# A change to a kernel

A Trainium2 kernel in Tile. Each change is traced through the code before it is run; then its result is given, and at the end why.

## The inputs

From the reference program:

~~~python
D_MODEL = 1024
BATCH = 1
SEQ = 1024
DEPTH = 2
GRID_W = 64
CTX_LEN = 256
N_MIXERS = 2
N_A = (DEPTH + N_MIXERS - 1) // N_MIXERS
N_B = DEPTH // N_MIXERS
LAST_CTX_READER = (DEPTH - 1) - ((DEPTH - 1) % N_MIXERS)
ALPHA = (2 * DEPTH) ** 0.25
BETA = (8 * DEPTH) ** -0.25
GLA_HEADS = 4
GLA_DK = D_MODEL // 2
GLA_DV = D_MODEL
GLA_DK_HEAD = GLA_DK // GLA_HEADS
GLA_DV_HEAD = GLA_DV // GLA_HEADS
GLA_RANK = 16
GLA_GATE_NORM = 16.0
GLA_CHUNK = GRID_W
GLA_Q_SCALE = GLA_DK_HEAD ** -0.5
GLA_CTX_COLS = GLA_DK + GLA_DV + 2 * GLA_RANK
GLA_IN = GLA_CTX_COLS + GLA_DK + GLA_DV
GM_WIDTH = 3 * D_MODEL
GM_GROUPS = 4
GM_CHUNK = 128
GM_ROWS_PER_CHUNK = GM_CHUNK // GRID_W
FFN_HIDDEN = -(-8 * D_MODEL // (3 * 256)) * 256
kernel_name = 'hybrid_gla_gmlp_prefix_dit'
_drawn_inputs = setup_inputs
def setup_inputs(seed: int = 0) -> dict:
    key = jax.random.key(seed)
    ks = jax.random.split(key, 24)
    D = D_MODEL
    def nrm(k, shape, s):
        return jax.random.normal(k, shape, jnp.float32) * s
    return {
        'x': nrm(ks[0], (BATCH, SEQ, D), 1.0),
        'c': nrm(ks[1], (BATCH, D), 1.0),
        'ctx': nrm(ks[2], (BATCH, CTX_LEN, D), 1.0),
        'c_ctx': nrm(ks[3], (D,), 1.0),
        'mod_w': nrm(ks[4], (DEPTH, D, 6 * D), 0.5 * D ** -0.5),
        'mod_b': nrm(ks[5], (DEPTH, 6 * D), 0.02),
        'ln_g': 1.0 + nrm(ks[6], (DEPTH, 2, D), 0.02),
        'ln_b': nrm(ks[7], (DEPTH, 2, D), 0.02),
        'gla_w_in': nrm(ks[8], (N_A, D, GLA_IN), D ** -0.5),
        'gla_w_decay': nrm(ks[9], (N_A, 2, GLA_RANK, GLA_DK), GLA_RANK ** -0.5),
        'gla_b_decay': 1.0 + nrm(ks[10], (N_A, 2, GLA_DK), 0.1),
        'gla_norm_g': 1.0 + nrm(ks[11], (N_A, GLA_DV_HEAD), 0.02),
        'gla_w_out': nrm(ks[12], (N_A, GLA_DV, D), BETA * GLA_DV ** -0.5),
        'gm_w_in': nrm(ks[13], (N_B, D, 2 * GM_WIDTH), D ** -0.5),
        'gm_ln_g': 1.0 + nrm(ks[14], (N_B, GM_WIDTH), 0.02),
        'gm_ln_b': nrm(ks[15], (N_B, GM_WIDTH), 0.02),
        'gm_w_s': nrm(ks[16], (N_B, GM_GROUPS, GM_CHUNK, GM_CHUNK), GM_CHUNK ** -0.5),
        'gm_b_s': 1.0 + nrm(ks[17], (N_B, GM_CHUNK, GM_GROUPS), 0.02),
        'gm_w_out': nrm(ks[18], (N_B, GM_WIDTH, D), BETA * GM_WIDTH ** -0.5),
        'ffn_w_gate': nrm(ks[19], (DEPTH, D, FFN_HIDDEN), D ** -0.5),
        'ffn_w_up': nrm(ks[20], (DEPTH, D, FFN_HIDDEN), D ** -0.5),
        'ffn_w_down': nrm(ks[21], (DEPTH, FFN_HIDDEN, D), BETA * FFN_HIDDEN ** -0.5),
    }
def setup_inputs(seed=0):
    import zlib
    import numpy as np
    out = dict(_drawn_inputs(seed))
    spreads = {}
    factors = {'ctx': 6.738,
     'c_ctx': 8.0,
     'mod_b': 4.215,
     'gla_w_decay': 4.64,
     'gla_b_decay': 8.0,
     'gla_norm_g': 39.487,
     'gm_ln_g': 47.88,
     'gm_ln_b': 50.073,
     'gm_b_s': 51.106}
    for name, (base, spread) in spreads.items():
        noise = np.random.default_rng([zlib.crc32(name.encode()), seed]).standard_normal(out[name].shape)
        drawn = base * np.exp(spread * noise) if base else spread * noise
        out[name] = __import__('jax').numpy.asarray(drawn.astype(out[name].dtype))
    for name, factor in factors.items():
        out[name] = (out[name] * factor).astype(out[name].dtype)
    return out
~~~

## The kernel

This version passes the check below. Parts that the changes do not touch are left out, as marked.

~~~python
import math
from contextlib import ExitStack
import concourse.bass as bass
import concourse.tile as tile
from concourse import mybir
from concourse._compat import with_exitstack
F32 = mybir.dt.float32
F32R = mybir.dt.float32r
U32 = mybir.dt.uint32
NOSYNC = mybir.DependencyInfo(mybir.DependencyClass.NoSync, mybir.DependencyReason.DATA)
AF = mybir.ActivationFunctionType
ALU = mybir.AluOpType
P = 128
D = 1024
NF = D // P
T = 1024
NT = T // P
LC = 256
NH = 4
DKH = 128
DVH = 256
RANK = 16
GATE_NORM = 16.0
CTX_COLS = 512 + 1024 + 32
HID = 2816
NHID = HID // P
GMW = 3072
NGM = GMW // P
GMG = 4
DEPTH = 2
ALPHA = (2 * DEPTH) ** 0.25
Q_SCALE = DKH ** -0.5
LN_EPS = 1e-5
RMS_EPS = 1e-6
NPOOL = 2
MID = 4
FB = 4
BG = 2
EARLY = 4
OGB = [[0, 1], [2, 3, 4], [5, 6, 7]]
# ... lines 41 to 50 left out
):
    nc = tc.nc
    V = nc.vector
    S = nc.scalar
    G = nc.gpsimd
    PSUM = bass.MemoryType.PSUM
    DRAM = bass.MemoryType.DRAM
    cp = ctx.enter_context(tc.tile_pool(name="cp", bufs=1))
    rp = ctx.enter_context(tc.tile_pool(name="rp", bufs=4))
    wp = ctx.enter_context(tc.tile_pool(name="wp", bufs=8))
    zp = ctx.enter_context(tc.tile_pool(name="zp", bufs=33))
    sp = ctx.enter_context(tc.tile_pool(name="sp", bufs=8))
    kp = ctx.enter_context(tc.tile_pool(name="kp", bufs=6))
    tpool = ctx.enter_context(tc.tile_pool(name="tp", bufs=10))
    pm = ctx.enter_context(tc.tile_pool(name="pm", bufs=4, space=PSUM))
    pa = ctx.enter_context(tc.tile_pool(name="pa", bufs=4, space=PSUM))
    dr = ctx.enter_context(tc.tile_pool(name="dr", bufs=1, space=DRAM))
    cnt = [0]
    def nm(s):
        cnt[0] += 1
        return f"{s}_{cnt[0]}"
    def R(shape=(P, D), dt=F32):
        return rp.tile(list(shape), dt, tag="r", name=nm("raw"))
    def W(shape, dt=F32R):
        return wp.tile(list(shape), dt, tag="w", name=nm("w"))
    def Z(shape=(P, D), dt=F32, name="z"):
        return zp.tile(list(shape), dt, tag="z", name=nm(name))
    def SS(shape=(P, 512), dt=F32, name="s"):
        return sp.tile(list(shape), dt, tag="s", name=nm(name))
    def KK(shape=(P, P), dt=F32, name="k"):
        return kp.tile(list(shape), dt, tag="k", name=nm(name))
    def TT(n=8, name="t"):
        return tpool.tile([P, n], F32, tag="t", name=nm(name))
    def PM(shape=(P, 512)):
        return pm.tile(list(shape), F32, tag="pm", name=nm("pm"))
    def PA(shape=(P, 512)):
        return pa.tile(list(shape), F32, tag="pa", name=nm("pa"))
    def f32(ap):
        return ap.bitcast(F32)
    def sub_lo(lo, src, hi):
        V.tensor_tensor(out=lo, in0=src, in1=f32(hi), op=ALU.subtract)
    def mm3(ps, lhs, rhs, first, last):
        nc.tensor.matmul(ps, lhsT=lhs[0], rhs=rhs[0], start=first, stop=False)
        nc.tensor.matmul(ps, lhsT=lhs[0], rhs=rhs[1], start=False, stop=False)
        nc.tensor.matmul(ps, lhsT=lhs[1], rhs=rhs[0], start=False, stop=last)
    def mmf(ps, lhsT, rhs, first=True, last=True):
        nc.tensor.matmul(ps, lhsT=lhsT, rhs=rhs, start=first, stop=last)
    cst_t = cp.tile([P, 3 * P], F32, name="cst_t")
    nc.sync.dma_start(cst_t, cst)
    ident = cst_t[:, 0:P]
    diag2 = cst_t[:, P:2 * P]
    ones = cst_t[:, 2 * P:3 * P]
    msk_t = cp.tile([P, P], U32, name="msk_t")
# ... lines 104 to 114 left out
    cols0 = cp.tile([P, 34], F32, name="cols0")
    cols1 = cp.tile([P, 80], F32, name="cols1")
    ps = PA()
    nc.tensor.transpose(ps[:, 0:34], vec0[0:34, :], ident[0:34, 0:34])
    S.activation(cols0[:, 0:16].rearrange("p (f w) -> p f w", w=2),
                 ps[:, 0:16].rearrange("p (w f) -> p f w", w=2), AF.Silu)
    V.tensor_copy(cols0[:, 16:34], ps[:, 16:34])
    ps = PA()
    nc.tensor.transpose(ps[:, 0:80], vec1[0:80, :], ident[0:80, 0:80])
    V.tensor_copy(cols1, ps[:, 0:80])
    norm_col = cols0[:, 16:18]
    def ada_acc(i, n):
# ... lines 127 to 129 left out
        for kt in range(NF):
# ... lines 131 to 133 left out
            if kt == 0:
                V.tensor_scalar(acc, raw, sc, None, op0=ALU.mult)
                V.tensor_tensor(out=acc[0:1, :], in0=acc[0:1, :], in1=brow[0:1, :], op=ALU.add)
            else:
                V.scalar_tensor_tensor(acc, raw, sc, acc, op0=ALU.mult, op1=ALU.add)
            if kt < NF - 1:
                yield
        return acc
    box = {}
    pending = []
    def background(steps):
        for _ in range(steps):
            if not pending:
                return
            try:
                next(pending[0])
            except StopIteration:
                pending.pop(0)
    def ada_col(acc, dst):
        ps = PA()
        for f in range(NF):
            mmf(ps[:, f:f + 1], acc[:, f * P:(f + 1) * P], ones[:, 0:1])
        V.tensor_copy(dst, ps[:, 0:NF])
    def ada_row(key, i, n):
        acc = yield from ada_acc(i, n)
        d = dr.tile([1, D], F32, name="row_" + key)
        for hh in range(2):
            sl = slice(hh * 512, (hh + 1) * 512)
            ps = PA()
            mmf(ps, ones, acc[:, sl])
            row = SS(name="grow")
            S.copy(row[0:1, :], ps[0:1, :])
            nc.sync.dma_start(d[:, sl], row[0:1, :])
        box[key] = d[0, :]
        yield
    def col_tile(name):
        return cp.tile([P, NF], F32, name=name)
    def next_cols(key, i, s, li, n_sh, n_sc):
        Sc, Bc = col_tile("S" + key), col_tile("B" + key)
        ada_col((yield from ada_acc(li, n_sh)), Bc)
        yield
        ada_col((yield from ada_acc(li, n_sc)), Sc)
        V.tensor_scalar(Sc, Sc, 1.0, None, op0=ALU.add)
        t = TT(name="lb")
        o = 48 + (i * 2 + s) * 8
        V.tensor_tensor(out=t[:, 0:NF], in0=cols1[:, o:o + 8], in1=Sc, op=ALU.mult)
        V.tensor_tensor(out=Bc, in0=Bc, in1=t[:, 0:NF], op=ALU.add)
        V.tensor_scalar(Sc, Sc, 1.0 / ALPHA, None, op0=ALU.mult)
        box[key] = (Sc, Bc)
        yield
    S0 = [col_tile("S0a"), col_tile("S0c")]
    B0 = [col_tile("B0a"), col_tile("B0c")]
    for n in range(2):
        rows, sums = PM(), Z((P, 2, 512), name="ada")
        for kt in range(NF):
            raw = R()
            nc.sync.dma_start(raw, mod_w[0, kt * P:(kt + 1) * P, n * D:(n + 1) * D])
            mmf(rows[0:2, :], cols0[:, 2 * kt:2 * kt + 2], raw[:, 0:512], kt == 0, kt == NF - 1)
            for cond in range(2):
                sc = cols0[:, 2 * kt + cond:2 * kt + cond + 1]
                if kt == 0:
                    V.tensor_scalar(sums[:, cond, :], raw[:, 512:1024], sc, None, op0=ALU.mult)
                else:
                    V.scalar_tensor_tensor(sums[:, cond, :], raw[:, 512:1024], sc, sums[:, cond, :],
                                           op0=ALU.mult, op1=ALU.add)
        mrow = SS(name="mrow")
        S.copy(mrow[0:2, :], rows[0:2, :])
        ps = PA((P, NF, 2))
        for f in range(4):
            nc.tensor.transpose(ps[:, f, :], mrow[0:2, f * P:(f + 1) * P], ident[0:2, 0:2])
            for cond in range(2):
                mmf(ps[:, 4 + f, cond:cond + 1], sums[:, cond, f * P:(f + 1) * P], ones[:, 0:1])
        for cond in range(2):
            V.tensor_tensor(out=(B0, S0)[n][cond], in0=ps[:, :, cond], in1=cols0[:, 18 + n * 8:26 + n * 8], op=ALU.add)
            if n == 1:
                V.tensor_scalar(S0[cond], S0[cond], 1.0, None, op0=ALU.add)
    def new_a(half):
        return [[Z((P, 2, 512), F32R, "a") for _ in range(4)] for _ in range(2)]
    def make_a(src, Sc, Bc, dst, n):
        w = n * P
        for f in range(NF):
            ps = PA((P, w))
            for t in range(n):
                nc.tensor.transpose(ps[:, t * P:(t + 1) * P], src[t][:, f * P:(f + 1) * P], ident)
            av = SS((P, w), name="av")
            S.activation(av, ps, AF.Identity, scale=Sc[:, f:f + 1], bias=Bc[:, f:f + 1])
            hi, lo = dst(f)
            V.tensor_copy(hi, av)
            sub_lo(lo, av, hi)
    A = [None, None]
    def a_dst(half):
        return lambda f: (A[half][0][f // 2][:, f % 2, :], A[half][1][f // 2][:, f % 2, :])
    def a_rhs(kt, half):
        return [A[half][p][kt // 2][:, kt % 2, :] for p in range(2)]
    def a_lhs(kt, t):
        o = (t % 4) * P
        return [A[t // 4][p][kt // 2][:, kt % 2, o:o + P] for p in range(2)]
    def a_dst2(tp):
        half, o = tp // 2, (tp % 2) * 256
        return lambda f: tuple(A[half][p][f // 2][:, f % 2, o:o + 256] for p in range(2))
    def load2(src, tp):
        ts = []
        for t in range(2):
            xt = Z(name="xt")
            nc.sync.dma_start(xt, src[0, (tp * 2 + t) * P:(tp * 2 + t + 1) * P, :])
            ts.append(xt)
        return ts
    def make_x(tp):
        if tp % 2 == 0:
            A[tp // 2] = new_a(tp // 2)
        make_a(load2(x, tp), S0[0], B0[0], a_dst2(tp), 2)
    AC = [[None] * 2 for _ in range(2)]
    def make_ctx():
        for p in range(2):
            for g in range(2):
                AC[p][g] = Z((P, 4, LC), F32R, "ac")
        make_a(load2(ctx_in, 0), S0[1], B0[1], lambda f: (AC[0][f // 4][:, f % 4, :], AC[1][f // 4][:, f % 4, :]), 2)
    def ac_rhs(kt):
        return [AC[p][kt // 4][:, kt % 4, :] for p in range(2)]
    def ac_lhs(kt, t):
        return [AC[p][kt // 4][:, kt % 4, t * P:(t + 1) * P] for p in range(2)]
    def w_col(w, c0):
        raw = R((P, NF, P))
        nc.sync.dma_start(raw, w[:, c0:c0 + P].rearrange("(k p) c -> p k c", p=P))
        hi, lo = W((P, NF, P)), W((P, NF, P))
        S.copy(hi, raw)
        sub_lo(lo, raw, hi)
        return hi, lo
    def w_blk(w, c0):
        his, los = [], []
        for g in range(2):
            raw = R((P, 4, 256))
            nc.sync.dma_start(
                raw, w[g * 512:(g + 1) * 512, c0:c0 + 256].rearrange("(k p) c -> p k c", p=P))
            hi, lo = W((P, 4, 256)), W((P, 4, 256))
            S.copy(hi, raw)
            sub_lo(lo, raw, hi)
            his.append(hi)
            los.append(lo)
        return lambda kt: [his[kt // 4][:, kt % 4, :], los[kt // 4][:, kt % 4, :]]
    def w_down(w, j, grow, after=None, early=False):
        raw = Z(name="wraw") if early else R()
        load = nc.sync.dma_start(raw, w[j * P:(j + 1) * P, :])
        if early:
            queue_after(load, after)
        G.tensor_tensor(out=raw, in0=raw, in1=grow, op=ALU.mult)
        hi, lo = Z(dt=F32R, name="wd"), Z(dt=F32R, name="wd") if early else W((P, D))
        queue_after(S.copy(hi, raw), after)
        sub_lo(lo, raw, hi)
        return hi, lo
    def queue_after(ins, after):
        if after is not None:
            tc.add_manual_dep(ins.ins, after.ins.name, NOSYNC, reason="slot order")
        return ins
    def proj_col(ps, w, rhs):
        for kt in range(NF):
            mm3(ps, [w[0][:, kt, :], w[1][:, kt, :]], rhs(kt), kt == 0, kt == NF - 1)
    def proj_tok(ps, wb, lhs):
        for kt in range(NF):
            mm3(ps, lhs(kt), wb(kt), kt == 0, kt == NF - 1)
    w_in = gla_w_in[0]
    v_d = dr.tile([T, D], F32, name="v_d")
    r_d = dr.tile([T, D], F32, name="r_d")
    pending += [next_cols("SB1", 0, 0, 0, 3, 4), ada_row("g1", 0, 2), ada_row("g2", 0, 5)]
    later = [next_cols("SB2", 0, 1, 1, 0, 1), ada_row("g3", 1, 2), next_cols("SB3", 1, 0, 1, 3, 4), ada_row("g4", 1, 5)]
    pending += later[:EARLY]
    for rb in range(NH):
        wb = w_blk(w_in, CTX_COLS + 512 + rb * 256)
        for tpair in range(NT // 2):
            if rb == 0:
                make_x(tpair)
            ps = PM((P, 2, 256))
            for q in range(2):
                proj_tok(ps[:, q, :], wb, lambda kt: a_lhs(kt, tpair * 2 + q))
            rt = SS((P, 2, 256), name="rt")
            silu_i = S.activation(rt, ps, AF.Silu)
# ... lines 310 to 314 left out
    def load_set(name, after):
        pre = S.preload_act_table_set(name)
        tc.add_manual_dep(pre.ins, after.ins.name, NOSYNC, reason="table set")
        return pre
    def after_set(ins, pre):
        tc.add_manual_dep(ins.ins, pre.ins.name, NOSYNC, reason="table set")
        return ins
    expln = load_set("natural_log_exp_and_others", silu_i)
    raw = R((P, NF, 32))
    nc.sync.dma_start(raw, w_in[:, 1536:1568].rearrange("(k p) c -> p k c", p=P))
    wa = [W((P, NF, 4, 32)), W((P, NF, 4, 32))]
    for g in range(4):
        S.copy(wa[0][:, :, g, :], raw)
        sub_lo(wa[1][:, :, g, :], raw, wa[0][:, :, g, :])
    AS = Z((P, T), F32R, "AS")
    ASC = cp.tile([P, LC], F32R, name="ASC")
    def stack(dst, ps, n):
        S.copy(dst[0:96, :], ps[0:96, :])
        V.tensor_tensor(out=dst[64:96, :], in0=ps[64:96, :], in1=f32(dst[64:96, :]), op=ALU.subtract)
        V.tensor_copy(dst[96:128, :], one_rows[96:128, 0:n])
# ... lines 335 to 337 left out
    for half in range(2):
        ps = PM()
        proj_col(ps, wa_v, lambda kt: a_rhs(kt, half))
        stack(AS[:, half * 512:(half + 1) * 512], ps, 512)
    WS = Z((P, 2, 512), F32R, "WS")
    wraw = R((P, 2, 512))
    V.memset(wraw, 0.0)
    for d in range(2):
# ... lines 346 to 348 left out
        for r0 in (96, 97):
            nc.sync.dma_start(wraw[r0:r0 + 1, d, :], gla_b_decay[0, d:d + 1, :])
    S.copy(WS, wraw)
    wlo = W((P, 2, 512))
    sub_lo(wlo, wraw, WS)
    V.tensor_copy(WS[32:64], f32(wlo[32:64]))
    V.tensor_scalar(wraw[96:128], f32(wlo[96:128]), ident[96:128, 97:98], None, op0=ALU.mult)
    V.scalar_tensor_tensor(WS[96:128], f32(WS[96:128]), ident[96:128, 96:97], wraw[96:128],
                           op0=ALU.mult, op1=ALU.add)
    raw = R()
    nc.sync.dma_start(raw, tri)
    TR = Z((P, D), F32R, "TR")
    V.tensor_copy(TR, raw)
    TF = TR[:, 0:512]
    TFK = TR[:, 382:512]
    TBB = TR[:, 640:1024]
    TBK = TR[:, 512:642]
    KQ = {}
    def qk_proj(c0, scale, key, half, ctile=None):
        tiles = KQ.setdefault(key, [None] * 4)
        for q in range(2):
            tiles[half * 2 + q] = Z((P, NH, 256), name=key)
        for h in range(NH):
            w = w_col(w_in, c0 + h * P)
            ps = PM()
            proj_col(ps, w, lambda kt: a_rhs(kt, half))
            for q in range(2):
                dst = tiles[half * 2 + q][:, h, :]
                src = ps[:, q * 256:(q + 1) * 256]
                if q:
                    S.activation(dst, src, AF.Copy, scale=scale)
                else:
                    V.tensor_scalar(dst, src, scale, None, op0=ALU.mult)
            if ctile is not None:
                ps = PM((P, LC))
                proj_col(ps, w, ac_rhs)
                S.copy(ctile[:, h, :], ps)
            yield
    def v_proj(half, with_ctx):
        for vb in range(NH):
            wb = w_blk(w_in, 512 + vb * 256)
            for tpair in range(half * 2, half * 2 + 2):
                ps = PM((P, 2, 256))
                for q in range(2):
                    proj_tok(ps[:, q, :], wb, lambda kt: a_lhs(kt, tpair * 2 + q))
                vt = SS((P, 2, 256), name="vt")
                S.copy(vt, ps)
                nc.sync.dma_start(
                    v_d[tpair * 256:(tpair + 1) * 256, vb * 256:(vb + 1) * 256].rearrange(
                        "(q p) c -> p q c", p=P), vt)
                yield
            if with_ctx:
                ps = PM((P, 2, 256))
                for q in range(2):
                    proj_tok(ps[:, q, :], wb, lambda kt: ac_lhs(kt, q))
                S.copy(VC[vb // 2][:, vb % 2], ps)
                yield
    def kq(key, t, h0, h1):
        o = (t % 2) * P
        return KQ[key][t // 2][:, h0:h1, o:o + P]
    kc = Z((P, NH, LC), name="kc")
    VC = [Z((P, 2, 2, 256), name="vc") for _ in range(2)]
    for _ in qk_proj(0, 1.0, "k", 1, kc):
        background(BG)
    ps = PM((P, LC))
    proj_col(ps, wa_v, ac_rhs)
    stack(ASC, ps, LC)
    for _ in v_proj(1, True):
        background(BG)
    def gates(d, stk, o):
        ps = PM()
        mmf(ps, stk[:, o:o + P], WS[:, d, :])
        u = SS(name="u")
        S.activation(u, ps, AF.Abs)
        after_set(S.activation(u, u, AF.Exp, scale=-1.0), expln)
        S.activation(u, u, AF.Ln, bias=1.0)
        V.scalar_tensor_tensor(u, ps, 0.0, u, op0=ALU.min, op1=ALU.subtract)
        g = Z((P, 2, 512), F32R, "g")
        S.copy(g[:, 0, :], u)
        sub_lo(g[:, 1, :], u, g[:, 0, :])
        return g
    def cums(ps, g, h, tmat):
        nc.tensor.matmul(ps, lhsT=g[:, 0, h * P:(h + 1) * P], rhs=tmat, start=True, stop=False)
        nc.tensor.matmul(ps, lhsT=g[:, 1, h * P:(h + 1) * P], rhs=tmat, start=False, stop=True)
    def kst_update(d, g, kview, vview, s_old, s_new):
        tmat, e0, dl = ((TFK, 2, 1), (TBK, 0, 128))[d]
        for hp in range(2):
            ps = PA((P, 2, 130))
            for q in range(2):
                cums(ps[:, q, :], g, hp * 2 + q, tmat)
            ek = Z((P, 1024))
            E = ek[:, 0:260].rearrange("p (q c) -> p q c", q=2)
            after_set(S.activation(E, ps, AF.Exp), expln)
            ks = ek[:, 260:516].rearrange("p (q c) -> p q c", q=2)
            V.tensor_tensor(out=ks, in0=kview(hp * 2, hp * 2 + 2), in1=E[:, :, e0:e0 + P], op=ALU.mult)
            pt = PA((P, 2, P))
            for q in range(2):
                nc.tensor.transpose(pt[:, q, :], ks[:, q, :], ident)
            kt_ = ek[:, 516:772].rearrange("p (q c) -> p q c", q=2)
            S.copy(kt_, pt)
            po = PA((P, 2, 256))
            for q in range(2):
                mmf(po[:, q, :], kt_[:, q, :], vview(hp * 2 + q))
            if s_old is None:
                V.tensor_copy(s_new[:, hp * 2:hp * 2 + 2, :], po)
            else:
                for q in range(2):
                    h = hp * 2 + q
                    V.scalar_tensor_tensor(s_new[:, h, :], s_old[:, h, :], E[:, q, dl:dl + 1],
                                           po[:, q, :], op0=ALU.mult, op1=ALU.add)
            yield
    S_ctx = [None, None]
    Sb = [None] * NT
    gb = {}
    def state():
        return Z((P, NH, 256), name="S")
    def context_chain():
        for d in (1, 0):
            st = None
            for ti in ((0, 1), (1, 0))[d]:
                g = gates(d, ASC, ti * P)
                new = state()
                yield from kst_update(
                    d, g, lambda h0, h1: kc[:, h0:h1, ti * P:(ti + 1) * P],
                    lambda h: VC[h // 2][:, h % 2, ti, :], st, new)
                st = new
            S_ctx[d] = st
        Sb[NT - 1] = S_ctx[1]
        gb[NT - 1] = gates(1, AS, (NT - 1) * P)
    def backward(ts):
        for t in ts:
            vt = Z(name="vt")
            nc.sync.dma_start(vt, v_d[t * P:(t + 1) * P, :])
            if t > 1:
                gb[t - 1] = gates(1, AS, (t - 1) * P)
            Sb[t - 1] = state()
            yield from kst_update(1, gb.pop(t), lambda h0, h1: kq("k", t, h0, h1),
                                  lambda h: vt[:, h * 256:(h + 1) * 256], Sb[t], Sb[t - 1])
    def interleave(chain, work):
        chain, work = chain_of(chain), chain_of(work)
        while True:
            a = next(chain, chain)
            b = next(work, chain)
            background(BG)
            if a is chain and b is chain:
                break
    def chain_of(gens):
        for g in gens:
            yield from g
    interleave([context_chain(), backward(range(NT - 1, 3, -1))],
               [qk_proj(CTX_COLS, Q_SCALE, "q", 1), qk_proj(0, 1.0, "k", 0), v_proj(0, False)])
    interleave([backward(range(3, 0, -1))], [qk_proj(CTX_COLS, Q_SCALE, "q", 0)])
    background(99)
    def rstd(ss, n, scale, eps, sqrt=False):
        v = TT(name="var")[:, 0:n]
        V.tensor_scalar(v, ss, scale, eps, op0=ALU.mult, op1=ALU.add)
        y = TT(name="y")[:, 0:n]
        if sqrt:
            S.activation(y, v, AF.Sqrt)
            V.reciprocal(y, y)
        else:
            S.activation(y, v, AF.Ln)
            S.activation(y, y, AF.Exp, scale=-0.5)
        w = TT(name="nw")[:, 0:n]
        V.tensor_tensor(out=w, in0=y, in1=y, op=ALU.mult)
        V.tensor_tensor(out=w, in0=w, in1=v, op=ALU.mult)
        V.tensor_scalar(w, w, -0.5, 1.5, op0=ALU.mult, op1=ALU.add)
        V.tensor_tensor(out=y, in0=y, in1=w, op=ALU.mult)
        return y
    OG = [Z(name="ogt") for _ in range(NT)]
    NS = NT * NH
    St = {0: S_ctx[0]}
    tok, heads = {}, {}
    def stage0(t):
        tk = tok[t] = {"g": [gates(0, AS, t * P), gates(1, AS, t * P)]}
        tk["v"] = R()
        nc.sync.dma_start(tk["v"], v_d[t * P:(t + 1) * P, :])
        tk["r"] = R()
        nc.sync.dma_start(tk["r"], r_d[t * P:(t + 1) * P, :])
    def stage1(n):
        t, h = divmod(n, NH)
        g = tok[t]["g"]
        pf = PM()
        cums(pf, g[0], h, TF)
        pb = PM((P, 384))
        cums(pb, g[1], h, TBB)
        E = W((P, 8, P), F32)
        S.activation(E[:, 0:4, :], pf.rearrange("p (a c) -> p a c", c=P), AF.Exp)
        S.activation(E[:, 4:7, :], pb.rearrange("p (a c) -> p a c", c=P), AF.Exp)
        qh = kq("q", t, h, h + 1)
        kh = kq("k", t, h, h + 1)
        Q = W((P, 8, P), F32)
        box["F"] = V.tensor_tensor(out=Q[:, 0:4:2, :], in0=E[:, 0:4:2, :], in1=qh.to_broadcast([P, 2, P]), op=ALU.mult)
        V.tensor_tensor(out=Q[:, 1:4:2, :], in0=E[:, 1:4:2, :], in1=kh.to_broadcast([P, 2, P]), op=ALU.mult)
        V.tensor_tensor(out=Q[:, 4:6, :], in0=E[:, 4:6, :], in1=qh.to_broadcast([P, 2, P]), op=ALU.mult)
        V.tensor_tensor(out=Q[:, 6:7, :], in0=E[:, 6:7, :], in1=kh, op=ALU.mult)
        heads[n] = {"E": E, "Q": Q}
    def stage2(n):
        hd = heads[n]
        Q = hd["Q"]
        px = PA((P, 3, P))
        mmf(px[:, 0, :], Q[:, 1, :], Q[:, 0, :])
        mmf(px[:, 1, :], Q[:, 6, :], Q[:, 5, :])
        nc.tensor.transpose(px[:, 2, :], Q[:, 3, :], ident)
        X = hd["X"] = KK(name="X")
        V.tensor_tensor(out=X, in0=px[:, 0, :], in1=diag2, op=ALU.mult)
        V.copy_predicated(X, msk_t, px[:, 1, :])
        kT = hd["kT"] = KK(name="kT")
        S.copy(kT, px[:, 2, :])
    def stage3(n):
        t, h = divmod(n, NH)
        hd, tk = heads.pop(n), tok[t]
        if h == 0:
            tk["ssq"] = TT(name="ssq")
            if t < NT - 1:
                St[t + 1] = Z((P, NH, 256), name="S")
        if h % 2 == 0:
            tk["po"] = PA((P, 2, 256))
        vt, po = tk["v"], tk["po"]
        vh = vt[:, h * 256:(h + 1) * 256]
        oh = po[:, h % 2, :]
        mmf(oh, hd["Q"][:, 2, :], St[t][:, h, :], True, False)
        mmf(oh, hd["Q"][:, 4, :], Sb[t][:, h, :], False, False)
        mmf(oh, hd["X"], vh, False, True)
        if t < NT - 1:
            pst = PA((P, 256))
            mmf(pst, hd["kT"], vh)
            V.scalar_tensor_tensor(St[t + 1][:, h, :], St[t][:, h, :], hd["E"][:, 2, P - 1:P], pst,
                                   op0=ALU.mult, op1=ALU.add)
        junk = SS((P, 256), name="junk")
        S.activation(junk, oh, AF.Square, accum_out=tk["ssq"][:, h:h + 1])
        if h % 2 == 1:
            y = rstd(tk["ssq"][:, h - 1:h + 1], 2, 1.0 / DVH, RMS_EPS)
            for q in range(2):
                hh = h - 1 + q
                V.scalar_tensor_tensor(OG[t][:, hh * 256:(hh + 1) * 256], po[:, q, :], y[:, q:q + 1],
                                       tk["r"][:, hh * 256:(hh + 1) * 256], op0=ALU.mult, op1=ALU.mult)
    def row_tile(src, scale, after=None):
        row = Z(name="row")
        if scale == 1.0:
            queue_after(nc.sync.dma_start(row, src.partition_broadcast(P)), after)
            return row
        raw = R()
        nc.sync.dma_start(raw, src.partition_broadcast(P))
        queue_after(S.activation(row, raw, AF.Copy, scale=scale), after)
        return row
    def og_weights(fs):
        return [w_down(gla_w_out[0], f, box["g1t"], None, fs[0] == 0) for f in fs]
    stage0(0)
    for n in range(NS + 2):
        if n == NS - FB:
            box["g1t"] = row_tile(box["g1"], 1.0)
            box["wd0"] = og_weights(OGB[0])
        if n % NH == 0 and n // NH + 1 < NT:
            stage0(n // NH + 1)
        if n < NS:
            stage1(n)
# ... lines 606 to 609 left out
    def down_tok(t, lhs, wds):
        res = []
        for ch in range(2):
            ps = PA()
            n = len(wds)
            for j in range(n):
                mm3(ps, lhs(j, t), [w[:, ch * 512:(ch + 1) * 512] for w in wds[j]], j == 0, j == n - 1)
            res.append(ps)
        return res
    def add_acc(acc, pss):
        for ch in range(2):
            sl = slice(ch * 512, (ch + 1) * 512)
            V.tensor_tensor(out=acc[:, sl], in0=acc[:, sl], in1=pss[ch], op=ALU.add)
    def stats_tok(acc):
        st = kp.tile([P, 2, 6], F32, tag="st", name=nm("st"))
        for ch in range(2):
            V.bn_stats(out=st[:, ch, :], in_=acc[:, ch * 512:(ch + 1) * 512])
        mv = TT(name="mv")
        V.bn_aggr(out=mv[:, 0:2], in_=st)
        return mv[:, 0:1], rstd(mv[:, 1:2], 1, 1.0, LN_EPS, True)
    TI = {"T2": (0, 0), "T1": (0, 1), "T3": (1, 0), "T4": (1, 1)}
    TB = [None, None]
    def make_t(src, Sc, Bc, half):
# ... lines 633 to 636 left out
        for f in range(4):
            bs = []
            for g in range(2):
                ff = g * 4 + f
                ps = PA()
                for t in range(4):
                    nc.tensor.transpose(ps[:, t * P:(t + 1) * P], src[t][:, ff * P:(ff + 1) * P], ident)
                bv = SS(name="bv")
                S.activation(bv, ps, AF.Identity, scale=Sc[:, ff:ff + 1], bias=Bc[:, ff:ff + 1])
# ... lines 646 to 652 left out
            def split(dst, v, e):
                S.copy(dst[0], v)
                e.tensor_tensor(out=dst[1], in0=v, in1=f32(dst[0]), op=ALU.subtract)
            fo = f % 2
# ... lines 657 to 660 left out
    def t_op(i, kt, half, p):
        b11, b2, tt = TB[half]
        if i == "B11":
            return b11[p][:, kt, :]
        if i in ("B21", "B22"):
            o = 0 if i == "B21" else 256
            return b2[p][kt // 2][:, kt % 2, o:o + 256]
        m, w = TI[i]
        return tt[p][m][kt // 2][:, w, kt % 2, :]
    PROD = [("A11", "B11", 0), ("S2", "T2", 1), ("S1", "T1", 2), ("A12", "B21", 0),
            ("S3", "T3", 1), ("S4", "B22", 2), ("A22", "T4", 1)]
    def w_ops(blk, split):
        a11, a12, a21, a22, s3 = blk
        sub, add = ALU.subtract, ALU.add
        yield split(a11)
        G.tensor_tensor(out=s3, in0=a11, in1=a21, op=sub)
        V.tensor_tensor(out=a21, in0=a21, in1=a22, op=add)
        V.tensor_tensor(out=a11, in0=a21, in1=a11, op=sub)
        yield split(a11)
        yield split(a21)
        yield split(a12)
        G.tensor_tensor(out=a12, in0=a12, in1=a11, op=sub)
        yield split(s3)
        yield split(a12)
        yield split(a22)
    def run_units(units):
        ops = list(units[0][0]())
        yield
        for n, (_, product, accs, hs, use) in enumerate(units):
            nxt = units[n + 1][0]() if n + 1 < len(units) else None
            xs = accs()
            x1, x2, x3 = xs
            r, new, spare = {}, [], []
            def piece(k, like):
                if hs is None or len(hs) == 2:
                    r[k] = [SS(name=k) for _ in like]
                else:
                    if not spare:
                        t = SS(name=k)
                        spare.extend([t[:, 256:512], t[:, 0:256]])
                    r[k] = [spare.pop()]
                return zip(r[k], like)
            for m, (_, i, x) in enumerate(PROD):
                product(xs[x], ops[m], i, m < 3)
                if m == 0:
                    for d, q in piece("p1", x1):
                        box["p1"] = S.copy(d, cut(q, hs))
                elif m == 1 or m == 4:
                    for (d, q), p in zip(piece("u2" if m == 1 else "u3", x2), r["p1"]):
                        V.tensor_tensor(out=d, in0=p, in1=cut(q, hs), op=ALU.add)
                elif m == 2:
                    for d, q in piece("e", x3):
                        S.copy(d, cut(q, hs))
                if nxt is not None:
                    new.append(next(nxt))
            ops = new
            use(xs, r)
            yield
    def cut(t, hs):
        if hs is None or len(hs) == 2:
            return t
        return t[:, hs[0] * 256:hs[0] * 256 + 256]
    def unit_col(w, c0, hs, use):
        def operands():
            raws = []
            for g in range(2):
                raw = R((P, 4, 256))
                nc.sync.dma_start(
                    raw, w[g * 512:(g + 1) * 512, c0:c0 + 256].rearrange("(k p) c -> p k c", p=P))
                raws.append(raw)
            s3 = SS((P, 4, P), name="s3")
            return w_ops((raws[0][:, :, 0:P], raws[1][:, :, 0:P], raws[0][:, :, P:256], raws[1][:, :, P:256], s3),
                         split)
        def split(src):
            op = W((P, 2, 4, P))
            S.copy(op[:, 0], src)
            sub_lo(op[:, 1], src, op[:, 0])
            return op
        def product(ps, op, i, first):
            for h in hs:
                o = ps[0][:, h * 256:(h + 1) * 256]
                for kt in range(4):
                    for n, (a, b) in enumerate(((0, 0), (0, 1), (1, 0))):
                        nc.tensor.matmul(o, lhsT=op[:, a, kt, :], rhs=t_op(i, kt, h, b),
                                         start=first and h == hs[0] and kt == 0 and n == 0, stop=kt == 3 and n == 2,
                                         skip_group_check=True)
        return operands, product, lambda: ([PM()], [PM()], [PA()]), hs, use
    def halves(t, hs, w):
        return t.rearrange("p (h w t) -> p h w t", h=len(hs), w=2)[:, :, w, :]
    def h3(t, hs):
        return cut(t, hs).rearrange("p (h t) -> p h t", t=256)
    def r3(t):
        return t.rearrange("p (h t) -> p h t", t=256)
    def act_blocks(func, ga, gb, xs, r, hs):
        S.activation(halves(ga, hs, 0), h3(xs[0][0], hs), func)
        V.tensor_tensor(out=halves(gb, hs, 0), in0=r3(r["p1"][0]), in1=h3(xs[1][0], hs), op=ALU.add)
        last = G.tensor_tensor(out=halves(gb, hs, 1), in0=r3(r["u3"][0]), in1=r3(r["e"][0]), op=ALU.add)
        V.tensor_tensor(out=halves(ga, hs, 1), in0=r3(r["u2"][0]), in1=h3(xs[2][0], hs), op=ALU.add)
        S.activation(halves(ga, hs, 1), halves(ga, hs, 1), func)
        S.activation(gb, gb, func)
        return last
    def mul_blocks(ga, gb, xs, r, hs):
        def mul(e, dst, in1):
            e.tensor_tensor(out=dst, in0=dst, in1=in1, op=ALU.mult)
        mul(V, halves(ga, hs, 0), h3(xs[0][0], hs))
        for k, x, g, w in (("p1", 1, gb, 0), ("u2", 2, ga, 1)):
            t = r[k][0]
            V.tensor_tensor(out=t, in0=t, in1=cut(xs[x][0], hs), op=ALU.add)
            mul(V, halves(g, hs, w), r3(t))
        t = r["u3"][0]
        G.tensor_tensor(out=t, in0=t, in1=r["e"][0], op=ALU.add)
        mul(G, halves(gb, hs, 1), r3(t))
    def store_rows(dst, c0, ga, gb, hs):
        sl = slice(hs[0] * 512, (hs[-1] + 1) * 512)
        nc.sync.dma_start(dst[c0:c0 + P, sl], ga)
        nc.sync.dma_start(dst[c0 + P:c0 + 2 * P, sl], gb)
    def unit_order(n):
        return [(0, [0]), (0, [1])] + [(u, [0, 1]) for u in range(1, n)]
    acc = [None] * NT
    def finish_next(i, s, key, xn_d, after):
        grow = row_tile(ln_g[i, s], ALPHA, after)
        def norm(a, t):
            mean, y = stats_tok(a)
            if t % 4 < NPOOL:
                my = TT(name="my")[:, 0:1]
                V.scalar_tensor_tensor(my, mean, -1.0, y, op0=ALU.mult, op1=ALU.mult)
                S.activation(a, a, AF.Identity, scale=y, bias=my)
                G.tensor_tensor(out=a, in0=a, in1=grow, op=ALU.mult)
            else:
                V.scalar_tensor_tensor(a, a, mean, grow, op0=ALU.subtract, op1=ALU.mult)
                S.activation(a, a, AF.Copy, scale=y)
        def finish(half):
            ts = range(half * 4, half * 4 + 4)
            make_t([acc[t] for t in ts], *box[key], half)
            for t in ts:
                nc.sync.dma_start(xn_d[t * P:(t + 1) * P, :], acc[t])
        return norm, finish
    def finish_out(after):
        grow, brow = row_tile(ln_g[1, 1], 1.0, after), row_tile(ln_b[1, 1], 1.0, after)
        def norm(a, t):
            mean, y = stats_tok(a)
            V.scalar_tensor_tensor(a, a, mean, grow, op0=ALU.subtract, op1=ALU.mult)
            V.scalar_tensor_tensor(a, a, y, brow, op0=ALU.mult, op1=ALU.add)
            nc.sync.dma_start(out[0, t * P:(t + 1) * P, :], a)
        return norm, lambda half: None
    def last_block(run, js, finish, units):
        run(js, range(4), True)
        run(js, range(4, MID), True)
        finish(0)
        next(units, None)
        run(js, range(MID, 8), True)
        next(units, None)
        finish(1)
        for _ in units:
            pass
    def residual(i, s, xn_d):
        def start(after):
            for t in range(NT):
                acc[t] = Z(name="acc")
                queue_after(nc.sync.dma_start(acc[t], xn_d[t * P:(t + 1) * P, :]), after)
            brow = row_tile(ln_b[i, s], ALPHA, after)
            return lambda t: G.tensor_tensor(out=acc[t], in0=acc[t], in1=brow, op=ALU.add)
        return start
    def out_product(n, hidden, w_out, gate, fin, after, start, units):
        grow = row_tile(gate, 1.0, after)
        hT, wds = {}, {}
        def prep(js):
            for j in js:
                wds[j] = w_down(w_out, j, grow, after=after)
                hT[j] = hidden(j, after)
        def run(js, ts, last=False):
            lhs = lambda jj, t: [hT[js[jj]][p][:, t * P:(t + 1) * P] for p in range(2)]
            for t in ts:
                add_acc(acc[t], down_tok(t, lhs, [wds[j] for j in js]))
                if last:
                    norm(acc[t], t)
        sizes = [3] * (n // 3) if n % 3 == 0 else [3] * (n // 3 - 2) + [2, 2, 3] if n % 3 == 1 else None
        blocks = [list(range(sum(sizes[:b]), sum(sizes[:b + 1]))) for b in range(len(sizes))]
        prep(blocks[0])
        offset = start(after)
        norm, finish = fin(after)
        for b in range(len(blocks) - 1):
            prep(blocks[b + 1])
            run(blocks[b], range(NT))
            if b < 2:
                for t in range(b * 4, b * 4 + 4):
                    offset(t)
        last_block(run, blocks[-1], finish, units)
    def loaded(src):
        def hidden(j, after):
            raw = R()
            nc.sync.dma_start(raw, src[j * P:(j + 1) * P, :])
            hi, lo = [Z((P, T), F32R, "hT") for _ in range(2)]
            queue_after(S.copy(hi, raw), after)
            sub_lo(lo, raw, hi)
            return hi, lo
        return hidden
# ... lines 858 to 871 left out
    xn1 = dr.tile([T, D], F32, name="xn1")
    norm, finish = finish_next(0, 0, "SB1", xn1, box["F"])
    def og_run(ops, ts, last=False):
        lhs, wds, first = ops
        for t in ts:
# ... lines 877 to 888 left out
    def og_ops(fs):
        wds = box["wd0"] if fs[0] == 0 else og_weights(fs)
        return og_lhs(fs), wds, fs[0] == 0
    def ffn_units(i, h_d, steps):
        tiles = {}
        def gate(u, hs):
            def use(xs, r):
                if len(hs) == 1:
                    tiles[u] = [SS(name="gate"), SS(name="gate")]
                else:
                    tiles[u] = [Z(name="gate"), Z(name="gate")]
                box["last"] = act_blocks(AF.Silu, *tiles[u], xs, r, hs)
            return unit_col(ffn_w_gate[i], u * 256, hs, use)
        def up(u, hs):
            def use(xs, r):
                mul_blocks(*tiles[u], xs, r, hs)
                store_rows(h_d, u * 256, *tiles[u], hs)
                background(steps)
            return unit_col(ffn_w_up[i], u * 256, hs, use)
        return run_units([k(u, hs) for u, hs in unit_order(HID // 256) for k in (gate, up)])
    def ffn_down(i, h_d, key, ln, xn_d, fin, units):
        out_product(NHID, loaded(h_d), ffn_w_down[i], box[key], fin, box["last"],
                    residual(*ln, xn_d), units)
    h0_d = dr.tile([HID, T], F32, name="h0_d")
    h1_d = dr.tile([HID, T], F32, name="h1_d")
    xn2 = dr.tile([T, D], F32, name="xn2")
    xn3 = dr.tile([T, D], F32, name="xn3")
# ... lines 916 to 924 left out
    gv_d = dr.tile([T, GMW], F32, name="gv_d")
    gu_d = dr.tile([GMW, T], F32, name="gu_d")
    NVB = GMW // 512
    gst = cp.tile([P, NT, NVB, 6], F32, name="gst")
    def unit_tok(w, c0, vb, hs):
        def load(g, o):
            raw = R((P, 4, 256))
            nc.sync.dma_start(raw, w[g * 512:(g + 1) * 512, c0 + o:c0 + o + 256].rearrange("(k p) c -> p k c", p=P))
            return raw
        def operands():
            return w_ops((load(0, 0), load(1, 0), load(0, 256), load(1, 256), Z((P, 4, 256), name="s3")), split)
        def split(src):
            hi, lo = W((P, 4, 256)), W((P, 4, 256))
            S.copy(hi, src)
            sub_lo(lo, src, hi)
            return hi, lo
        def product(ps, op, i, first):
            for hi_, h in enumerate(hs):
                for q in range(2):
                    o = ps[hi_][:, q * 256:(q + 1) * 256]
                    for kt in range(4):
                        for n, (a, b) in enumerate(((0, 0), (0, 1), (1, 0))):
                            nc.tensor.matmul(o, lhsT=t_op(i, kt, h, b)[:, q * P:(q + 1) * P], rhs=op[a][:, kt, :],
                                             start=first and q == 0 and kt == 0 and n == 0, stop=kt == 3 and n == 2,
                                             skip_group_check=True)
        nh = len(hs)
        def accs():
            return [PM() for _ in range(nh)], [PM() for _ in range(nh)], [PA() for _ in range(nh)]
# ... lines 953 to 972 left out
    mv = cp.tile([P, NT, 2], F32, name="gmv")
    gr = cp.tile([P, 2, NT], F32, name="grs")
    bs_col = cp.tile([P, GMG], F32, name="bs_col")
# ... lines 976 to 978 left out
    def v_stats():
        for t in range(NT):
            V.bn_aggr(out=mv[:, t, :], in_=gst[:, t])
        V.tensor_copy(gr[:, 0, :], rstd(mv[:, :, 1], NT, 1.0, LN_EPS, True))
        V.scalar_tensor_tensor(gr[:, 1, :], mv[:, :, 0], -1.0, gr[:, 0, :], op0=ALU.mult, op1=ALU.mult)
# ... lines 984 to 986 left out
        ps = PA((P, 3, P))
# ... lines 988 to 997 left out
    def v_load(ct):
        vh = vhs[ct] = R((P, NT, P))
        nc.sync.dma_start(vh, gv_d[:, ct * P:(ct + 1) * P].rearrange("(t p) c -> p t c", p=P))
        for t in range(NT):
            S.activation(vh[:, t, :], vh[:, t, :], AF.Identity, scale=gr[:, 0, t:t + 1], bias=gr[:, 1, t:t + 1])
# ... lines 1003 to 1007 left out
        vh = vhs.pop(ct)
# ... lines 1009 to 1035 left out
    def gm_units():
        return run_units([unit_tok(gw_in, GMW + vb * 512, vb, hs)
                          for vb, hs in [(0, [0]), (0, [1])] + [(b, [0, 1]) for b in range(1, NVB)]]
                         + [unit_u(u) for u in range(GMW // 256)])
# ... lines 1040 to 1043 left out
_INS = ['x', 'c', 'ctx', 'c_ctx', 'mod_w', 'mod_b', 'ln_g', 'ln_b', 'gla_w_in', 'gla_w_decay',
        'gla_b_decay', 'gla_norm_g', 'gla_w_out', 'gm_w_in', 'gm_ln_g', 'gm_ln_b', 'gm_w_s', 'gm_b_s',
        'gm_w_out', 'ffn_w_gate', 'ffn_w_up', 'ffn_w_down']
_OUTS = [((1, T, D), 'float32')]
# ... lines 1048 to 1054 left out
    def f(a):
        return a.astype(np.float32) / np.float32(GATE_NORM)
# ... lines 1057 to 1063 left out
def kernel(**inputs):
# ... lines 1065 to 1073 left out
    for name, a in given.items():
        a = _np.ascontiguousarray(a)
        arrays[f"in_{name}_dram"] = a
        args.append(nc.dram_tensor(f"in_{name}_dram", a.shape, _mybir.dt.from_np(a.dtype), kind="ExternalInput").ap())
    for i, (shape, dtype) in enumerate(_OUTS):
        dt = _mybir.dt.from_np(_np.dtype(dtype))
        args.append(nc.dram_tensor(f"out_{i}_dram", shape, dt, kind="ExternalOutput").ap())
# ... lines 1081 to 1085 left out
~~~

## The check

Each version is built for the chip and then run in the instruction-level simulator with its race detector on. The run must end, and the outputs must be finite and agree with the reference within bounds. A version can fail by a data race, a semaphore race, a deadlock, NaN or inf, wrong values, a read of memory that it has not written, or a refusal by the build. The simulator fills memory that was never written with NaN and refuses most reads of bytes that still belong to an earlier tile. Tile gives a tile its slot at its first write; tiles of one tag take their slots in the order in which the code first writes them, while other ready work may be reordered; a deadlock over slots is found when the kernel is built.

## Change 1, to the kernel above

~~~diff
--- before.py
+++ after.py
@@ -430,74 +430,79 @@
     def cums(ps, g, h, tmat):
         nc.tensor.matmul(ps, lhsT=g[:, 0, h * P:(h + 1) * P], rhs=tmat, start=True, stop=False)
         nc.tensor.matmul(ps, lhsT=g[:, 1, h * P:(h + 1) * P], rhs=tmat, start=False, stop=True)
-    def kst_update(d, g, kview, vview, s_old, s_new):
-        tmat, e0, dl = ((TFK, 2, 1), (TBK, 0, 128))[d]
-        for hp in range(2):
-            ps = PA((P, 2, 130))
-            for q in range(2):
-                cums(ps[:, q, :], g, hp * 2 + q, tmat)
-            ek = Z((P, 1024))
-            E = ek[:, 0:260].rearrange("p (q c) -> p q c", q=2)
-            after_set(S.activation(E, ps, AF.Exp), expln)
-            ks = ek[:, 260:516].rearrange("p (q c) -> p q c", q=2)
-            V.tensor_tensor(out=ks, in0=kview(hp * 2, hp * 2 + 2), in1=E[:, :, e0:e0 + P], op=ALU.mult)
-            pt = PA((P, 2, P))
-            for q in range(2):
-                nc.tensor.transpose(pt[:, q, :], ks[:, q, :], ident)
-            kt_ = ek[:, 516:772].rearrange("p (q c) -> p q c", q=2)
-            S.copy(kt_, pt)
-            po = PA((P, 2, 256))
-            for q in range(2):
-                mmf(po[:, q, :], kt_[:, q, :], vview(hp * 2 + q))
-            if s_old is None:
-                V.tensor_copy(s_new[:, hp * 2:hp * 2 + 2, :], po)
-            else:
+    S_ctx = [None, None]
+    Sb = [None] * NT
+    def ctx_step(d, n):
+        ti = (n, 1 - n)[d]
+        def put(new):
+            S_ctx[d] = new
+            if d == 1:
+                Sb[NT - 1] = new
+        return dict(d=d, stk=ASC, o=ti * P, old=lambda: S_ctx[d], put=put,
+                    k=lambda h0, h1: kc[:, h0:h1, ti * P:(ti + 1) * P],
+                    v=lambda: lambda h: VC[h // 2][:, h % 2, ti, :])
+    def back_step(t):
+        def put(new):
+            Sb[t - 1] = new
+        def load():
+            vt = Z(name="vt")
+            nc.sync.dma_start(vt, v_d[t * P:(t + 1) * P, :])
+            return lambda h: vt[:, h * 256:(h + 1) * 256]
+        return dict(d=1, stk=AS, o=t * P, old=lambda: Sb[t], put=put, v=load,
+                    k=lambda h0, h1: kq("k", t, h0, h1))
+    def chain(steps):
+        def decay(s):
+            s["g"] = gates(s["d"], s["stk"], s["o"])
+        def keys(s):
+            tmat, s["e0"], s["dl"] = ((TFK, 2, 1), (TBK, 0, 128))[s["d"]]
+            E = s["E"] = Z((P, 4, 256), name="E")
+            for hp in range(2):
+                ps = PA((P, 2, 130))
+                for q in range(2):
+                    cums(ps[:, q, :], s["g"], hp * 2 + q, tmat)
+                hs = slice(hp * 2, hp * 2 + 2)
+                after_set(S.activation(E[:, hs, 0:130], ps, AF.Exp), expln)
+                ks = E[:, hs, s["e0"]:s["e0"] + P]
+                V.tensor_tensor(out=ks, in0=s["k"](hp * 2, hp * 2 + 2), in1=ks, op=ALU.mult)
+            s["vh"] = s["v"]()
+        def turn(s):
+            for hp in range(2):
+                ks = s["E"][:, hp * 2:hp * 2 + 2, s["e0"]:s["e0"] + P]
+                pt = PA((P, 2, P))
+                for q in range(2):
+                    nc.tensor.transpose(pt[:, q, :], ks[:, q, :], ident)
+                S.copy(ks, pt)
+        def state(s):
+            old, new, E = s["old"](), Z((P, NH, 256), name="S"), s["E"]
+            for hp in range(2):
+                po = PA((P, 2, 256))
+                for q in range(2):
+                    mmf(po[:, q, :], E[:, hp * 2 + q, s["e0"]:s["e0"] + P], s["vh"](hp * 2 + q))
+                if old is None:
+                    V.tensor_copy(new[:, hp * 2:hp * 2 + 2, :], po)
+                    continue
                 for q in range(2):
                     h = hp * 2 + q
-                    V.scalar_tensor_tensor(s_new[:, h, :], s_old[:, h, :], E[:, q, dl:dl + 1],
+                    V.scalar_tensor_tensor(new[:, h, :], old[:, h, :], E[:, h, s["dl"]:s["dl"] + 1],
                                            po[:, q, :], op0=ALU.mult, op1=ALU.add)
+            s["put"](new)
+        for i in range(len(steps) + 3):
+            for back, stage in ((3, state), (2, turn), (1, keys), (0, decay)):
+                if 0 <= i - back < len(steps):
+                    stage(steps[i - back])
             yield
-    S_ctx = [None, None]
-    Sb = [None] * NT
-    gb = {}
-    def state():
-        return Z((P, NH, 256), name="S")
-    def context_chain():
-        for d in (1, 0):
-            st = None
-            for ti in ((0, 1), (1, 0))[d]:
-                g = gates(d, ASC, ti * P)
-                new = state()
-                yield from kst_update(
-                    d, g, lambda h0, h1: kc[:, h0:h1, ti * P:(ti + 1) * P],
-                    lambda h: VC[h // 2][:, h % 2, ti, :], st, new)
-                st = new
-            S_ctx[d] = st
-        Sb[NT - 1] = S_ctx[1]
-        gb[NT - 1] = gates(1, AS, (NT - 1) * P)
-    def backward(ts):
-        for t in ts:
-            vt = Z(name="vt")
-            nc.sync.dma_start(vt, v_d[t * P:(t + 1) * P, :])
-            if t > 1:
-                gb[t - 1] = gates(1, AS, (t - 1) * P)
-            Sb[t - 1] = state()
-            yield from kst_update(1, gb.pop(t), lambda h0, h1: kq("k", t, h0, h1),
-                                  lambda h: vt[:, h * 256:(h + 1) * 256], Sb[t], Sb[t - 1])
-    def interleave(chain, work):
-        chain, work = chain_of(chain), chain_of(work)
-        while True:
-            a = next(chain, chain)
-            b = next(work, chain)
+    steps = ([ctx_step(1, 0), ctx_step(1, 1), ctx_step(0, 0), ctx_step(0, 1)]
+             + [back_step(t) for t in range(NT - 1, 0, -1)])
+    slots = chain(steps)
+    done, item = 0, 0
+    for work in (qk_proj(CTX_COLS, Q_SCALE, "q", 1), qk_proj(0, 1.0, "k", 0), v_proj(0, False),
+                 qk_proj(CTX_COLS, Q_SCALE, "q", 0)):
+        for _ in work:
+            item += 1
+            while done < (len(steps) + 3) * item // 20:
+                next(slots, None)
+                done += 1
             background(BG)
-            if a is chain and b is chain:
-                break
-    def chain_of(gens):
-        for g in gens:
-            yield from g
-    interleave([context_chain(), backward(range(NT - 1, 3, -1))],
-               [qk_proj(CTX_COLS, Q_SCALE, "q", 1), qk_proj(0, 1.0, "k", 0), v_proj(0, False)])
-    interleave([backward(range(3, 0, -1))], [qk_proj(CTX_COLS, Q_SCALE, "q", 0)])
     background(99)
     def rstd(ss, n, scale, eps, sqrt=False):
         v = TT(name="var")[:, 0:n]
~~~

### Trace

1. The hunk in order.
   - `kst_update`, `context_chain`, `backward`, `interleave`, `chain_of`, `state` and `gb` go away.
   - `ctx_step` and `back_step` return dicts of closures over `S_ctx`, `Sb`, `kc`, `VC`, `KQ` and `v_d`.
   - `chain` runs four stages: `decay` (PM tile, one "z" g tile), `keys` (PA `[P,2,130]`, one "z" tile `E`, and for back steps one "z" tile `vt` loaded from `v_d`), `turn` (PA `[P,2,P]`) and `state` (PA `[P,2,256]`, one "z" S tile).
   - The driver counts `item` over four projections and advances `slots` by `(len(steps) + 3) * item // 20`.

2. Does the driver finish the chain? `len(steps)` is 4 + 7 = 11, so there are 14 slots, i = 0 to 13. Yields: q half 1 gives 4, k half 0 gives 4, `v_proj(0, False)` gives 4 x 2 = 8 (no `with_ctx` yield) and q half 0 gives 4, which is 20 in all. At item 20, 14*20//20 = 14, so i = 13 runs and its `state(steps[10])` writes `Sb[0]`. The constant 20 matches.

3. Are the step order and the old states right? `ti = (n, 1 - n)[d]` gives ti = 1, 0 for d = 1 and 0, 1 for d = 0, as in `((0, 1), (1, 0))[d]`. Step 0 sees `S_ctx[1]` None and takes the `tensor_copy`. Step 1 reads the state that step 0 put and sets `Sb[7]`. Step 2 sees `S_ctx[0]` None. Step 4 (t = 7) runs `state` at i = 7, after step 1 ran it at i = 4, so `Sb[7]` exists. `old` is called inside `state`, so it is not read early. `ti` and `t` are function parameters or locals per call, so no closure is bound late.

4. Does the in-place use of `E` lose the decay column? For d = 0, `e0` = 2 and `dl` = 1, so the product covers columns 2 to 129 and column 1 stays. For d = 1, `e0` = 0 and `dl` = 128, so columns 0 to 127 are overwritten and column 128 stays. `S.activation(E[:, hs, 0:130], ps, AF.Exp)` writes all of them first. The multiply reads and writes the same elements in one order, with no shifted overlap. `S.copy(ks, pt)` overwrites `ks` after both transposes have read it, an order Tile draws from the accesses. Each matmul lhsT is `[P,128]` fp32 in SBUF, and `po` is 2 x 256 fp32, exactly one 2 KiB bank. Nothing is lost here.

5. PSUM: `ps` holds 260 fp32, `pt` 256 and `po` 512, each within a bank. In `po` two single-matmul groups use disjoint columns. The second start clears written-bits, but the first group is already complete, and the Trainium skill's PSUM page says that a first matmul clears bits and not data. In `ps` each `cums` group closes before the next opens. This closes.

6. Slots of "z" (33). At item 18, i = 11. At its `state` there are `Sb[7..2]` 6, `S_ctx[0]` 1, KQ 8, AS/WS/TR 3 and A[0] 8, which is 26. In addition come E and vt for steps 8 and 9 (4) and the g of step 10 (1), giving 31. Once step 8 releases its two, `keys(10)` adds `E` and `vt`, again 31. A background accumulator may add one (`ada_acc` is partly left out), giving 32. At item 19, i = 12: 27 + 4 = 31. During q half 1 the base is 16 + 3 + kc 1 + VC 2 + KQ 4 = 26, plus g0, E0 and g1, which is 29. A cycle over slots is not visible, and the tight point still fits.

7. Who writes the k operand before `keys` reads it? For t = 7 to 4 it is `KQ["k"][3]` and `[2]`, written before the loop. For t = 3 it is `KQ["k"][1]`, written at items 5 to 8. `keys(steps[8])` is at i = 9, so it comes after 9 slots. 14*14//20 = 9 and 14*15//20 = 10, so i = 9 runs at item 15. The k half is long since written.

8. Who writes the bytes of `v_d` before `vt` reads them? `s["vh"] = s["v"]()` runs in `keys`, and `back_step` does `nc.sync.dma_start(vt, v_d[t * P:(t + 1) * P, :])`, all 1024 columns.
   - First trip: t = 7, step 4, keys at i = 5. Rows 896:1024 come from `v_proj(1, True)`, complete before the loop.
   - t = 4, step 7, keys at i = 8: rows 512:640, also complete.
   - t = 3, step 8, keys at i = 9, item 15: rows 384:512, which belong to tpair 1 of `v_proj(0, False)`.

9. How far is `v_proj(0, False)` at item 15? q takes items 1 to 4 and k takes items 5 to 8. v is then item 9 (vb 0, tpair 0), 10 (vb 0, tpair 1), 11 and 12 (vb 1), 13 and 14 (vb 2), 15 (vb 3, tpair 0), 16 (vb 3, tpair 1). The driver's `for _ in work` body runs after the yield, so at item 15 the store to `v_d[0:256, 768:1024]` is traced, but that to `v_d[256:512, 768:1024]` is not. The while loop at item 15 raises `done` from 9 to 10 and traces `keys(steps[8])` there. The load of `v_d[384:512, 0:1024]` thus includes columns 768:1024, which no earlier instruction wrote.

10. Could Tile turn the order round? Dependencies follow the traced order: the load comes first, and the later store to the same rows is a write after a read that waits for the load. So the store cannot supply the bytes on any schedule. The old code ran `backward(range(3, 0, -1))` only after the first `interleave` had exhausted `v_proj(0, False)`, and that separation is what went away.

11. Do the bytes matter? In `state(steps[8])` at i = 11, `s["vh"](3)` is `vt[:, 768:1024]`, the rhs of head 3. The sum goes into `Sb[2][:, 3, :]`, then `Sb[1]` and `Sb[0]`, which `stage3` reads for tokens 2, 1 and 0. Unwritten DRAM is NaN in the simulator, so NaN would follow if the read itself were let through.

12. The other late loads: t = 2 has keys at i = 10, item 16 (14*16//20 = 11), after vb 3, tpair 1 was traced. t = 1 has keys at i = 11, item 18, rows 128:256, complete at item 15. Only t = 3 is early, by one item.

13. Ranking. The slot count and the in-place `E` close. The load of `vt` for t = 3 is certain on every schedule and reads 128 x 256 fp32 of `v_d` that were never written. The forecast is a failure by that read, with NaN in head 3 of the backward states as the same fault seen later.

Verdict before the run: it reads memory that it has not written, or goes out of bounds (chance of passing: 3 in 100).

### Result

The version produced NaN or inf.

~~~text
NonfiniteError: v_d_230 has 32768 nan elements, 25%
~~~

## Trying a fix

Step 9 found it: the 32768 NaN elements of `v_d_230` are 128 rows by columns 768:1024, a quarter of the `vt` load for t = 3. A repair must trace that load after item 16; taking it in `turn` does so and keeps the driver's pacing.

~~~diff
--- before.py
+++ after.py
@@ -465,6 +465,6 @@
                 ks = E[:, hs, s["e0"]:s["e0"] + P]
                 V.tensor_tensor(out=ks, in0=s["k"](hp * 2, hp * 2 + 2), in1=ks, op=ALU.mult)
+        def turn(s):
             s["vh"] = s["v"]()
-        def turn(s):
             for hp in range(2):
                 ks = s["E"][:, hp * 2:hp * 2 + 2, s["e0"]:s["e0"] + P]
~~~

The load for t = 3 moves to i = 10, which runs at item 16, after the last store of `v_proj(0, False)` has been traced. Loads for t = 2 and t = 1 come at items 18 and 19. Each `vt` is still set before its `state`, one iteration later, and takes its "z" slot later, so slot pressure does not rise. The remaining risk is a second fault in the chain that the NaN stop hid, or a changed slot order; both look small. Chance of passing: 87 in 100.

The patched version passed the check.

The pass confirms that the load in `turn` cures the fault in the simulator; the patched version was not run on a chip. "after item 16" is loose to the point of false: the patched load is traced at item 16 itself, behind that item's store. Given up is lead time: every back step's `vt` load now comes one iteration before `state`, not two. Delaying the driver's count by an item, with a final drain, is another place.

## Why change 1 failed

Tile draws dependencies from the traced order of accesses. A store traced after a load of the same bytes is a write after a read, so it waits for the load and cannot supply it. Before the change, the first `interleave` exhausted `v_proj(0, False)` before `backward(range(3, 0, -1))` began.

A chip would be harmed too (not run). It would load whatever those DRAM bytes held into head 3 and carry it into `Sb[2]`, `Sb[1]` and `Sb[0]`.

The trace in hindsight. The forecast named the right fault, though the check reported it as NaN and not, as the verdict put it, as a read of unwritten memory. Steps 9 and 10 decided it: they placed `keys(steps[8])` before the store and showed that the store cannot overtake the load.

Step 11 left open whether the read would be "let through". The result names the NaN elements at `v_d` itself, the tensor being read, and no backward state.

Step 6 guessed at the partly left-out `ada_acc` ("may add one"). A slot deadlock is found at build, and this version got past the build, so that doubt is settled for it. The patched version passed, which supports the closings on in-place `E`, state order and PSUM groups in the simulator.

To carry over. When a change moves a consumer relative to its producer, as a driver that interleaves generators by a count does, work out where each read is traced, and check that the writes that must supply its bytes, in every column, are traced before it. Where both fall in one item, the order of tracing within the item decides.
